# A change to a kernel

A Trainium2 kernel in raw Bass. Each change is traced through the code before it is run; then its result is given, and at the end why.

## The inputs

From the reference program:

~~~python
D_MODEL = 1024
BATCH = 1
SEQ = 256
DEPTH = 2
N_MIXERS = 3
D_FF = 2816
N_SUB = 3
EPS = 1e-6
A_HEADS = 8
A_DK = D_MODEL // A_HEADS
A_DV = D_MODEL // A_HEADS
A_CHUNK = 64
B_HEADS = 8
B_DH = D_MODEL // (2 * B_HEADS)
B_ROT = B_DH // 4
ROPE_THETA = 500000.0
Q_BLOCK = 128
C_WIDTH = 3
N_A = (DEPTH + 2) // N_MIXERS
N_B = (DEPTH + 1) // N_MIXERS
N_C = DEPTH // N_MIXERS
HEAD_DIM = 64
NSA_HEADS = 8
NSA_KV_GROUPS = 2
NSA_HPG = NSA_HEADS // NSA_KV_GROUPS
NSA_WIDTH = NSA_HEADS * HEAD_DIM
KV_WIDTH = NSA_KV_GROUPS * HEAD_DIM
CMP_BLOCK = 32
CMP_STRIDE = 16
CMP_HIDDEN = 128
SEL_BLOCK = 64
SEL_TOPK = 16
WINDOW = 512
GM_GROUPS = 8
GM_CHUNK = 128
GM_WIDTH = GM_GROUPS * HEAD_DIM
N_BRANCH = 2
ROPE_THETA_2 = 10000.0
NEG = -1e30
FORCE = 1e4
IN_SIZES = [NSA_WIDTH, 6 * KV_WIDTH, 3 * NSA_HEADS, 2 * GM_WIDTH, D_MODEL, D_MODEL]
IN_WIDTH = sum(IN_SIZES)
IN_SPLITS = np.cumsum(IN_SIZES)[:-1].tolist()
_drawn_inputs = setup_inputs
def setup_inputs(seed=0):
    out = dict(first_inputs(seed))
    for name, value in second_inputs(seed + 1).items():
        if name != "x":
            out[name + "_2"] = value
    return out
def setup_inputs(seed=0):
    import zlib
    import numpy as np
    out = dict(_drawn_inputs(seed))
    spreads = {}
    factors = {'a_onorm': 4.339,
     'b_qk_g': 5.111,
     'b_subln': 54.256,
     'cmp_pe_2': 52.242,
     'gm_ln_g_2': 61.268,
     'gm_ln_b_2': 69.567,
     'gm_bs_2': 46.308,
     'cmp_w1_2': 3.975,
     'cmp_w2_2': 3.597,
     'ffn_w_in_2': 3.253,
     'ffn_w_out_2': 3.278}
    for name, (base, spread) in spreads.items():
        noise = np.random.default_rng([zlib.crc32(name.encode()), seed]).standard_normal(out[name].shape)
        drawn = base * np.exp(spread * noise) if base else spread * noise
        out[name] = __import__('jax').numpy.asarray(drawn.astype(out[name].dtype))
    for name, factor in factors.items():
        out[name] = (out[name] * factor).astype(out[name].dtype)
    return out
~~~

## The kernel

This version passes the check below. Parts that the changes do not touch are left out, as marked.

~~~python
import math
from contextlib import ExitStack
import concourse.bass as bass
from concourse import mybir
F32 = mybir.dt.float32
F32R = mybir.dt.float32r
I32 = mybir.dt.int32
ACT = mybir.ActivationFunctionType
ALU = mybir.AluOpType
AX = mybir.AxisListType.X
P = 128
S = 256
NT = S // P
D = 1024
ND = D // P
F = 2816
CF = 256
NF = F // CF
PIECE = 2048
RING = 3
ADA_RING = 2
ARENA = 13312
MODS = 9 * ND
EPS = 1e-6
NEG = -1e30
NCMP = (S - 32) // 16 + 1
LAMBDA_INIT = 0.8 - 0.6 * math.exp(-0.3)
TWO_PI = 2.0 * math.pi
PI_A = 6.28125
PI_B = math.floor((TWO_PI - PI_A) * 2 ** 19) / 2 ** 19
PI_C = TWO_PI - PI_A - PI_B
C_ID = 0
C_CAUSAL = C_ID + P
C_TRIL = C_CAUSAL + P
C_SCAN = C_TRIL + P
NLEVEL = 7
C_LEVEL = C_SCAN + 4 * S
C_CMPM = C_LEVEL + NLEVEL * P
C_CMPN = C_CMPM + NT * NCMP
C_COS = C_CMPN + NT * NCMP
C_SIN = C_COS + NT * 32
C_CCOS = C_SIN + NT * 32
C_CSIN = C_CCOS + 32
C_FREQ = C_CSIN + 32
C_END = C_FREQ + 8
N_CONST = 7
N_LATE = 6
class Tally:
    def __init__(self, **credits):
        self.n, self.i, self.per = dict(credits), None, {}
    def next(self, sem, by=1):
        name = label(sem)
        self.n[name] = self.n.get(name, 0) + by
        per = self.per.get(name, 0) if self.i is not None else 0
        return self.i * per + self.n[name] if per else self.n[name]
    def enter(self, i, per):
        self.i, self.per, self.before = i, {label(s): k for s, k in per}, dict(self.n)
    def leave(self, turns):
        for name in self.n:
            before, per = self.before.get(name, 0), self.per.get(name, 0)
            assert self.n[name] - before == per, (name, self.n[name] - before, per)
            self.n[name] = before + turns * per
        self.i, self.per = None, {}
def label(sem):
    return sem if isinstance(sem, str) else sem.name
def bc(ap, shape):
    return ap.broadcast_to(shape)
def build(nc, T, out, upto=99):
    with ExitStack() as ctx:
        def sb(name, shape, dt=F32):
            return ctx.enter_context(nc.sbuf_tensor(name, shape, dt))
        def sem(name):
            return ctx.enter_context(nc.semaphore(name))
        PY = ctx.enter_context(nc.psum_tensor("PY", [P, 4, 512], F32))
        GU = ctx.enter_context(nc.psum_tensor("GU", [P, 2, 512], F32))
        TM = ctx.enter_context(nc.psum_tensor("TM", [P, 2, 512], F32))
        PYt = PY[:, :, :].rearrange("p b (d s) -> p (b d) s", d=2)
        raw = sb("raw", [P, RING, PIECE])
        wH = sb("wH", [P, RING, PIECE], F32R)
        wL = sb("wL", [P, RING, PIECE], F32R)
        ada = sb("ada", [P, ADA_RING, PIECE])
        acc = sb("acc", [P, 512])
        x = sb("x", [P, NT, D])
        xn = sb("xn", [P, NT, D])
        xH = sb("xH", [P, ND, S], F32R)
        xL = sb("xL", [P, ND, S], F32R)
        hH = sb("hH", [P, 2, S], F32R)
        hL = sb("hL", [P, 2, S], F32R)
        sh = sb("sh", [P, 2, NT, CF])
        gB = sb("gB", [P, D])
        cst = sb("cst", [P, C_END])
        rows = sb("rows", [P, 6, P])
        cols = sb("cols", [P, P])
        bT = sb("bT", [P, 4 * MODS])
        mod = sb("mod", [P, 4 * MODS])
        cs = sb("cs", [P, 2 * ND])
        vb = sb("vb", [P, 5 * P])
        posi = sb("posi", [P, NT], I32)
        posf = sb("posf", [P, NT])
        turns_i = sb("turns_i", [P, NT, 8], I32)
        turns_f = sb("turns_f", [P, NT, 8])
        ang = sb("ang", [P, 2, NT, 8])
        wrap = sb("wrap", [P, 2, NT, 8])
        lam = sb("lam", [P, 8])
        ones = sb("ones", [P, 1])
        st = sb("st", [P, 8])
        rstd = sb("rstd", [P, NT])
        scl = sb("scl", [P, ND])
        gcol = sb("gcol", [P, ND])
        M = sb("M", [P, ARENA])
        modf = M[:, 0:2 * D].rearrange("p (t d s) -> p t d s", t=NT, d=ND)
        diag = M[:, 2 * D:2 * D + NT * P].rearrange("p (t s) -> p t s", t=NT)
        PT = PY[:, :, :].rearrange("p (t b) (d s) -> p t (b d) s", t=NT, s=P)
        xH2 = xH[:, :, :].rearrange("p (b d) s -> p b (d s)", d=2)
        xL2 = xL[:, :, :].rearrange("p (b d) s -> p b (d s)", d=2)
        ident = cst[:, C_ID:C_ID + P]
        shf = sh[:, :, :, :].rearrange("p a t f -> p (a t f)")
        k_, q_, b_ = (M[:, n * D:(n + 1) * D] for n in range(3))
        E = [M[:, n * D:(n + 1) * D] for n in (3, 4, 5)]
        att = M[:, 6 * D:7 * D].rearrange("p (h s) -> p h s", s=P)
        attX = M[:, 7 * D:7 * D + 512].rearrange("p (h s) -> p h s", s=P)
        v_ = M[:, 7 * D + 512:9 * D + 512].rearrange("p (t n) -> p t n", t=NT)
        g_ = M[:, 9 * D + 512:11 * D + 512].rearrange("p (t n) -> p t n", t=NT)
        qk_, sq_ = M[:, 0:D], M[:, D:2 * D]
        qT = M[:, 2 * D:4 * D].rearrange("p (h s) -> p h s", s=S)
        kT = M[:, 4 * D:6 * D].rearrange("p (h s) -> p h s", s=S)
        vB = M[:, 6 * D:8 * D].rearrange("p (t n) -> p t n", t=NT)
        p_ = [M[:, n * D:(n + 1) * D].rearrange("p (m s) -> p m s", s=S) for n in (8, 9)]
        a_ = [M[:, (20 + n) * 512:(21 + n) * 512].rearrange("p (h s) -> p h s", s=S) for n in range(2)]
        aT = [M[:, (22 + n) * 512:(23 + n) * 512] for n in range(2)]
        rot = M[:, 24 * 512:25 * 512].rearrange("p (n t g d) -> p n t g d", n=4, t=NT, g=8)
        on_ = [M[:, n * D:(n + 1) * D] for n in range(NT)]
        v2_ = M[:, 0:512].rearrange("p (b t n) -> p b t n", b=2, t=NT)
        qT2 = M[:, 512:1536].rearrange("p (h s) -> p h s", s=S)
        kT2 = M[:, 1536:2560].rearrange("p (b g s) -> p b g s", b=2, g=2)
        kcT = M[:, 2560:2592].rearrange("p (g n) -> p g n", g=2)
        vc_ = M[:, 2592:2720].rearrange("p (g n) -> p g n", g=2)
        gates = M[:, 2720:2768].rearrange("p (t h c b) -> p t h c b", t=NT, h=4, c=2)
        pc_ = M[:, 2768:3008].rearrange("p (c m n) -> p c m n", c=2, n=NCMP)
        pcf = M[:, 2768:3008].rearrange("p (m n) -> p m n", n=NCMP)
        kd_ = M[:, 3072:4096].rearrange("p (b t g c n) -> p b t g c n", b=2, t=NT, g=2, c=2)
        cT_ = M[:, 4096:5120].rearrange("p (j g s) -> p j g s", j=2, g=2)
        w1_ = [M[:, 5120:7168], M[:, 8192:10240]]
        rt_ = M[:, 7168:8192]
        a2_ = [M[:, n:n + D].rearrange("p (m s) -> p m s", s=S) for n in (3072, 4096)]
        aT2 = [M[:, n:n + D] for n in (5120, 6144)]
        yo_ = M[:, 7168:8192].rearrange("p (t n) -> p t n", t=NT)
        u_ = M[:, 8192:9216].rearrange("p (t n) -> p t n", t=NT)
        vg_ = M[:, 9216:10240].rearrange("p (t n) -> p t n", t=NT)
        ws_ = M[:, 10240:11264].rearrange("p (g s) -> p g s", s=P)
        wsT = M[:, 11264:12288]
        ln_ = M[:, 12288:13312].rearrange("p (a n) -> p a n", a=2)
        cd_ = xn[:, 0, :].rearrange("p (t m c n) -> p t m c n", t=NT, m=4, c=2)
        qr_ = xn[:, 1, :].rearrange("p (t n) -> p t n", t=NT)
        y_ = shf.rearrange("p (t n) -> p t n", t=NT)
        sg_ = [ada[:, n, :].rearrange("p (t n) -> p t n", t=NT) for n in range(2)]
        w2_ = sb("w2_", [P, 2, 64])
        peT = sb("peT", [P, 64])
        pec = sb("pec", [P, 2])
        hc_ = sb("hc_", [P, 2, 30])
        kct = rt_[:, 0:256].rearrange("p (n g d) -> p n g d", n=4, g=2)
        kcd = rt_[:, 256:512].rearrange("p (g c n) -> p g c n", g=2, c=2)
        bn_ = sb("bn_", [P, NT, 6])
        mv_ = sb("mv_", [P, NT, 2])
        C_ = lambda at, n: cst[:, at:at + n]
        cos2 = C_(C_COS, NT * 32).rearrange("p (t n) -> p t n", t=NT)
        sin2 = C_(C_SIN, NT * 32).rearrange("p (t n) -> p t n", t=NT)
        stu = sb("stu", [P, 2, 16])
        causal = cst[:, C_CAUSAL:C_CAUSAL + P]
        st8 = sb("st8", [P, 4, 32])
        GUf = GU[:, :, :].rearrange("p b n -> p (b n)")
        PAf = PY[:, 0:2, :].rearrange("p b n -> p (b n)")
        PBf = PY[:, 2:4, :].rearrange("p b n -> p (b n)")
        TMf = TM[:, :, :].rearrange("p b n -> p (b n)")
        s_const = sem("s_const")
        s_in = sem("s_in")
        s_late = sem("s_late")
        s_ones = sem("s_ones")
        s_raw = [sem(f"s_raw{i}") for i in range(RING)]
        s_high = sem("s_high")
        s_split = sem("s_split")
        s_eaten = sem("s_eaten")
        s_ada = [sem(f"s_ada{i}") for i in range(ADA_RING)]
        s_adafree = sem("s_adafree")
        s_direct = sem("s_direct")
        s_acc = sem("s_acc")
        s_modp = sem("s_modp")
        s_dve = sem("s_dve")
        s_act = sem("s_act")
        s_col = sem("s_col")
        s_cs = sem("s_cs")
        s_x = sem("s_x")
        s_ss = sem("s_ss")
        s_var = sem("s_var")
        s_sd = sem("s_sd")
        s_y = sem("s_y")
        s_xn = sem("s_xn")
        s_xt = sem("s_xt")
        s_modf0 = sem("s_modf0")
        s_modf1 = sem("s_modf1")
        s_xh = sem("s_xh")
        s_xl = sem("s_xl")
        s_scl = sem("s_scl")
        s_gcol = sem("s_gcol")
        s_gp = sem("s_gp")
        s_gb = sem("s_gb")
        s_silu = sem("s_silu")
        s_h = sem("s_h")
        s_ht = sem("s_ht")
        s_hh = sem("s_hh")
        s_hl = sem("s_hl")
        s_out = sem("s_out")
        s_readA = sem("s_readA")
        s_readD = sem("s_readD")
        s_key = sem("s_key")
        s_sigq = sem("s_sigq")
        s_ln = sem("s_ln")
        s_expo = sem("s_expo")
        s_decay = sem("s_decay")
        s_z = sem("s_z")
# ... lines 221 to 253 left out
        ONE = dict(ada="ada_w", wi="ffn_wi", wo="ffn_wo")
        TWO = dict(ada="ada_w_2", wi="ffn_w_in_2", wo="ffn_w_out_2")
        LAYERS = [(ONE, 0), (ONE, 1), (TWO, 0), (TWO, 1)]
        ADA_FIRST, ADA_REST = 8, 10
        PHASES = [(l, j) for l in range(4) for j in range(3)][:upto]
        PIECES = [20, 16, 26, 26]
        def ada_turns(l, j):
            if j == 0:
                return l, ADA_FIRST, ADA_REST
            return (l + 1, 0, ADA_FIRST) if l + 1 < len(LAYERS) else (l, 0, 0)
        MIX_CHUNKS = [(512, 512), (0, 512), (1024, 280), (1816, 512), (1304, 512), (2328, 512), (2840, 512),
                      (3352, 512), (3864, 512)]
        block = ctx.enter_context(nc.Block())
        @block.sync
        def _(sp):
            t = Tally()
            def load(view, k0, nk, lo, width):
                slot = t.next("piece") % RING
                sp.wait_ge(s_split, t.next(s_split))
                dst = raw[:, slot, 0:nk * width].rearrange("p (k n) -> p k n", k=nk)
                for q in range(2):
                    sp.dma_start(dst[:, q * nk // 2:(q + 1) * nk // 2, :],
                                 view[:, k0 + q * nk // 2:k0 + (q + 1) * nk // 2, lo:lo + width]
                                 ).then_inc(s_raw[slot], 16)
            def load_up(l, j, c, q):
                names, i = LAYERS[l]
                v = T[names["wi"]][i, j // 2].rearrange("(k p) (two f) -> p k two f", p=P, two=2)
                slot = t.next("piece") % RING
                sp.wait_ge(s_split, t.next(s_split))
                dst = raw[:, slot, :].rearrange("p (k two f) -> p k two f", k=4, two=2)
                for g in range(2):
                    sp.dma_start(dst[:, :, g, :], v[:, 4 * q:4 * q + 4, g, bass.ds(c * CF, CF)]
                                 ).then_inc(s_raw[slot], 16)
            def load_down(l, j, c):
                names, i = LAYERS[l]
                v = T[names["wo"]][i, j // 2].rearrange("(c k p) n -> c p k n", p=P, k=2)
                slot = t.next("piece") % RING
                sp.wait_ge(s_split, t.next(s_split))
                dst = raw[:, slot, :].rearrange("p (k n) -> p k n", k=2)
                for k in range(2):
                    sp.dma_start(dst[:, k, :], v[bass.ds(c, 1), :, k, :].rearrange("c p n -> p (c n)")
                                 ).then_inc(s_raw[slot], 16)
            def load_ada(l, c, q):
                names, i = LAYERS[l]
                v = T[names["ada"]][i].rearrange("(k p) n -> p k n", p=P)
                slot = t.next("ada") % ADA_RING
                sp.wait_ge(s_adafree, t.next(s_adafree))
                sp.dma_start(ada[:, slot, :].rearrange("p (k n) -> p k n", k=4),
                             v[:, 4 * q:4 * q + 4, bass.ds(c * 512, 512)]).then_inc(s_ada[slot], 16)
            def late_constants():
                sp.dma_start(cst[:, P:C_END], T["table"][:, P:C_END]).then_inc(s_late, 16)
                sp.dma_start(posi[:, :], T["positions"][0].rearrange("(t p) -> p t", p=P),
                             allow_slow_non_contiguous=True).then_inc(s_late, 16)
                for at, n, name in ((0, P, "a_onorm"), (P, P, "b_qk_g"), (2 * P, P, "b_subln"),
                                    (3 * P, 2 * P, "b_lam")):
                    sp.dma_start(vb[:, at:at + n], T[name].rearrange(
                        "a n -> (a n)" if len(T[name].shape) == 2 else "a b n -> (a b n)").unsqueeze(0).broadcast_to(
                        [P, n])).then_inc(s_late, 16)
            def ffn(l, j):
                load_up(l, j, 0, 0)
                load_up(l, j, 0, 1)
                if (l, j) == (0, 0):
                    late_constants()
                la, c0, turns = ada_turns(l, j)
                def loop(first, count, with_ada):
                    with sp.Fori(0, count) as i:
                        t.enter(i, [(s_split, 3), ("piece", 3), (s_adafree, 2 * with_ada), ("ada", 2 * with_ada)])
                        load_up(l, j, first + i, 0)
                        if with_ada and (l, j) == (2, 2):
                            sp.wait_ge(s_x, NT * (3 * l + 2))
                        if with_ada:
                            load_ada(la, c0 + i, 0)
                        load_up(l, j, first + i, 1)
                        if with_ada:
                            load_ada(la, c0 + i, 1)
                        load_down(l, j, first + i - 1)
                    t.leave(count)
                if turns:
                    loop(1, turns, 1)
                if turns < NF - 1:
                    loop(1 + turns, NF - 1 - turns, 0)
                load_down(l, j, NF - 1)
            sp.dma_start(rows[0:P, 0, :], T["vec_rows"]).then_inc(s_const, 16)
            sp.dma_start(ident, T["table"][:, C_ID:C_ID + P]).then_inc(s_const, 16)
            for l in range(4):
                sp.dma_start(rows[0:MODS, 1 + l, :], T["ada_b" if l < 2 else "ada_b_2"][l % 2].rearrange(
                    "(r n) -> r n", n=P)).then_inc(s_const, 16)
            sp.dma_start(rows[0:64, 5, :], T["cmp_pe_2"].rearrange("l j (k two) d -> (l j k) (two d)", two=2)
                         ).then_inc(s_const, 16)
            for c in range(ADA_FIRST):
                for q in range(2):
                    load_ada(0, c, q)
                if c == 2:
                    sp.dma_start(x[:, :, :], T["x"][0].rearrange("(t p) d -> p t d", p=P)).then_inc(s_in, 16)
            for l, j in PHASES:
                if j != 1:
                    ffn(l, j)
                elif l == 0:
                    w = T["a_w_in"][0].rearrange("(k p) n -> p k n", p=P)
                    for lo in (D, 0, 2 * D, 2 * D + 512, 3 * D, 3 * D + 512, D + 512, 512):
                        load(w, 0, 4, lo, 512)
                        load(w, 4, 4, lo, 512)
                    w = T["a_w_out"][0].rearrange("(k p) n -> p k n", p=P)
                    for lo in (0, 512):
                        load(w, 0, 4, lo, 512)
                        load(w, 4, 4, lo, 512)
                elif l == 1:
                    for name, halves in (("b_w_in", 6), ("b_w_out", 2)):
                        w = T[name][0].rearrange("(k p) n -> p k n", p=P)
                        for h in range(halves):
                            load(w, 0, 4, h * 512, 512)
                            load(w, 4, 4, h * 512, 512)
                else:
                    i = l - 2
                    sp.wait_ge(s_x, NT * (3 * l - 1))
                    for k in range(2):
                        for two in range(2):
                            sp.dma_start(w1_[k].rearrange("p (l f) -> p l f", f=P)[two * 64:(two + 1) * 64],
                                         T["cmp_w1_2"][i, k].rearrange("(l two) d f -> two d l f", two=2)[two]
                                         ).then_inc(s_w1, 16)
                    sp.dma_start(w2_[:, :, :], T["cmp_w2_2"][i].rearrange("j f d -> f j d")).then_inc(s_w1, 16)
                    sp.dma_start(ws_, T["gm_ws_2"][i].rearrange("g t s -> t g s")).then_inc(s_gm, 16)
                    for k, name in enumerate(("gm_ln_g_2", "gm_ln_b_2")):
                        sp.dma_start(ln_[:, k, :], T[name][i].unsqueeze(0).broadcast_to([P, 512])).then_inc(s_gm, 16)
                    w = T["mix_w_in_2"][i].rearrange("(k p) n -> p k n", p=P)
                    for lo, width in MIX_CHUNKS:
                        load(w, 0, 4, lo, width)
                        load(w, 4, 4, lo, width)
                    for h in range(2):
# ... lines 383 to 388 left out
            if len(PHASES) == 12:
                sp.wait_ge(s_x, NT * 11)
                sp.dma_start(ln_, T["final_g_2"].unsqueeze(0).broadcast_to([P, D])
                             .rearrange("p (a n) -> p a n", a=2)).then_inc(s_late, 16)
            sp.wait_ge(s_x, NT * (len(PHASES) + (len(PHASES) == 12)))
            sp.dma_start(out[0].rearrange("(t p) d -> p t d", p=P), x[:, :, :]).then_inc(s_out, 16)
            sp.wait_ge(s_out, 16)
        @block.scalar
        def _(act):
            t = Tally(done=RING)
            def cut(words=PIECE):
                slot = t.next("piece") % RING
                act.wait_ge(s_raw[slot], t.next(s_raw[slot], 32))
                act.wait_ge(s_eaten, t.next(s_eaten))
                act.activation(wH[:, slot, 0:words], raw[:, slot, 0:words], ACT.Copy).then_inc(s_high, 1)
            def root_table():
                act.activation(st[:, 7:8], ones[:, :], ACT.Sqrt)
            def root(i, first=False):
                if first:
                    act.wait_ge(s_in, 16)
                else:
                    act.wait_ge(s_x, t.next(s_x))
                act.activation(xn[:, i, :], x[:, i, :], ACT.Square, accum_out=st[:, i:i + 1]).then_inc(s_ss, 1)
                act.wait_ge(s_var, t.next(s_var))
                act.activation(st[:, 4 + i:5 + i], st[:, 2 + i:3 + i], ACT.Sqrt).then_inc(s_sd, 1)
# ... lines 414 to 420 left out
                    def high(b):
                        act.activation(xH[:, 2 * b:2 * b + 2, toks], modf[:, i, 2 * b:2 * b + 2, :],
                                       ACT.Copy).then_inc(s_xh, 1)
                    def modulate(b):
                        for d in (2 * b, 2 * b + 1):
                            ins = act.activation(modf[:, i, d, :], PT[:, i, d, :], ACT.Identity,
                                                 bias=mod[:, m + d:m + d + 1], scale=scl[:, d:d + 1])
                        ins.then_inc(s_modf1, 1)
# ... lines 429 to 441 left out
            def silu_gate():
                act.wait_ge(s_eaten, t.next("done", 2))
                act.activation(sh[:, 0, :, :], GU[:, :, 0:CF], ACT.Silu).then_inc(s_silu, 1)
            def hidden_high():
                act.wait_ge(s_ht, t.next(s_ht))
                act.activation(hH[:, :, :].rearrange("p f s -> p (f s)"), TM[:, 0, :], ACT.Copy).then_inc(s_hh, 1)
            def ffn(l, j):
                norm(l, j)
                silu_gate()
                def loop(count):
                    with act.Fori(0, count) as i:
                        t.enter(i, [("piece", 3), (s_eaten, 3), ("done", 3), (s_ht, 1)] + [(s, 32) for s in s_raw])
                        cut()
                        hidden_high()
                        cut()
                        cut()
                        silu_gate()
                        t.next("done")
                    t.leave(count)
# ... lines 461 to 467 left out
            def head_norm(src, dst):
                act.wait_ge(s_o, t.next(s_o))
                act.activation(dst, src, ACT.Square).then_inc(s_sq, 1)
            def head_root(n):
                act.wait_ge(s_hvar, t.next(s_hvar))
                act.activation(st8[:, 1, 0:n], st8[:, 0, 0:n], ACT.Sqrt).then_inc(s_hsd, 1)
            def evacuate(dst, src, func=ACT.Copy):
                act.wait_ge(s_eaten, t.next("done", 2))
                act.activation(dst, src, func).then_inc(s_readA, 1)
            def chained(instruction):
                instruction.then_inc(s_act, 1)
                act.wait_ge(s_act, t.next(s_act))
            def high_out(dst, src):
                act.wait_ge(s_ot, t.next(s_ot))
                act.activation(dst, src, ACT.Copy).then_inc(s_xh, 1)
# ... lines 483 to 520 left out
            def high_bank(b):
                act.wait_ge(s_ot, t.next(s_ot))
                act.activation(xH2[:, b, :], PY[:, b, :], ACT.Copy).then_inc(s_xh, 1)
            def exponentials(u, width):
                act.wait_ge(s_max, t.next(s_max))
                for m in range(4):
                    ins = act.activation(p_[u % 2][:, m, 0:width], p_[u % 2][:, m, 0:width], ACT.Exp,
                                         bias=stu[:, u % 2, m:m + 1], accum_out=stu[:, u % 2, 4 + m:5 + m])
                ins.then_inc(s_exp, 1)
            def weights_out(u, width):
                act.wait_ge(s_at, t.next(s_at))
                act.activation(aT[u % 2][:, 0:width], TM[:, u % 2, 0:width], ACT.Copy).then_inc(s_aT, 1)
# ... lines 533 to 568 left out
            def turned(dst, src):
                act.wait_ge(s_ot, t.next(s_ot))
                act.activation(dst, src, ACT.Copy).then_inc(s_aT, 1)
# ... lines 572 to 636 left out
                cut()
                cut()
                cut()
                cut()
                for b in range(4):
                    high_bank(b)
                cut()
                cut()
                t.next("done", 8)
            act.wait_ge(s_col, 1)
            act.activation(cs[:, :], TM[:, 0, 0:2 * ND], ACT.Silu).then_inc(s_cs, 1)
            for n, (l, j) in enumerate(PHASES):
                for _ in range(3):
                    cut()
                if j != 1:
                    ffn(l, j)
                elif l == 0:
                    hgrn()
                elif l == 1:
                    diff()
                else:
                    nsa(l)
            if len(PHASES) == 12:
                for i in range(NT):
                    root(i)
        @block.vector
        def _(dve):
            t = Tally(done=RING)
            def chained(instruction):
                instruction.then_inc(s_dve, 1)
                dve.wait_ge(s_dve, t.next(s_dve))
            def cut(words=PIECE):
                slot = t.next("piece") % RING
                dve.wait_ge(s_high, t.next(s_high))
                dve.tensor_tensor(wL[:, slot, 0:words], raw[:, slot, 0:words], wH[:, slot, 0:words],
                                  ALU.subtract).then_inc(s_split, 1)
            def ada_products(l, q, direct=0):
                slot = t.next("ada") % ADA_RING
                dve.wait_ge(s_ada[slot], t.next(s_ada[slot], 16))
                for k in range(4 - direct):
                    w = ada[:, slot, k * 512:(k + 1) * 512]
                    c = cs[:, (l // 2) * ND + 4 * q + k:(l // 2) * ND + 4 * q + k + 1]
                    if q == 0 and k == 0:
                        ins = dve.tensor_scalar(acc[:, :], w, c, None, ALU.mult)
                    else:
                        ins = dve.scalar_tensor_tensor(acc[:, :], w, c, acc[:, :], ALU.mult, ALU.add)
                    chained(ins)
                if direct:
                    dve.wait_ge(s_direct, t.next(s_direct))
                dve.sem_inc(s_adafree, 1)
                if q == 1:
                    dve.sem_inc(s_acc, 1)
            def ada_store(l, c, bank=TM[:, 1, :]):
                dve.wait_ge(s_modp, t.next(s_modp))
                at = l * MODS + 4 * c
                chained(dve.tensor_tensor(mod[:, bass.ds(at, 4)], bank[:, 0:4], bT[:, bass.ds(at, 4)], ALU.add))
            def root(i):
                dve.wait_ge(s_ss, t.next(s_ss))
                dve.tensor_scalar(st[:, 2 + i:3 + i], st[:, i:i + 1], 1.0 / D, EPS, ALU.mult, ALU.add
                                  ).then_inc(s_var, 1)
                dve.wait_ge(s_sd, t.next(s_sd))
                chained(dve.reciprocal(rstd[:, i:i + 1], st[:, 4 + i:5 + i]))
            def columns(l, j):
                m = (3 * l + j) * 3 * ND
                g = 2 * ND + (3 * l + j) * ND
                factor = 0.5 if j != 1 else 1.0
                gate = mod[:, m + 2 * ND:m + 3 * ND]
                if l < 2:
                    chained(dve.tensor_scalar(gcol[:, :], gate, 1.0, factor, ALU.add, ALU.mult))
                else:
                    chained(dve.tensor_scalar(gcol[:, :], gate, factor, None, ALU.mult))
                dve.tensor_copy(shf.rearrange("p (d n) -> p d n", n=P),
                                bc(gcol[:, :].unsqueeze(2), [P, ND, P])).then_inc(s_gcol, 1)
                dve.scalar_tensor_tensor(scl[:, :], mod[:, m + ND:m + 2 * ND], 1.0, cols[:, g:g + ND],
                                         ALU.add, ALU.mult).then_inc(s_scl, 1)
                dve.wait_ge(s_scl, t.next(s_scl))
            def gated_output(i):
                chained(dve.tensor_tensor(xn[:, i, :], PY[:, 2 * i:2 * i + 2, :].rearrange("p b n -> p (b n)"),
                                          gB[:, :], ALU.mult))
            def add_output(i):
                dve.tensor_tensor(x[:, i, :], x[:, i, :], xn[:, i, :], ALU.add).then_inc(s_x, 1)
            def boundary(l, j, pieces):
                m = (3 * l + j) * 3 * ND
                columns(l, j)
                if pieces:
                    dve.wait_ge(s_gb, t.next(s_gb))
                    dve.wait_ge(s_y, t.next(s_y))
                    gated_output(0)
# ... lines 725 to 746 left out
            def hidden():
                dve.wait_ge(s_silu, t.next(s_silu))
                dve.tensor_tensor(sh[:, 1, :, :], sh[:, 0, :, :], GU[:, :, CF:2 * CF], ALU.mult).then_inc(s_h, 1)
            def hidden_low():
                dve.wait_ge(s_hh, t.next(s_hh))
                dve.tensor_tensor(hL[:, :, :].rearrange("p f s -> p (f s)"), TM[:, 0, :],
                                  hH[:, :, :].rearrange("p f s -> p (f s)"), ALU.subtract).then_inc(s_hl, 1)
            def ffn(l, j):
                hidden()
                la, c0, turns = ada_turns(l, j)
                def loop(count, with_ada):
                    with dve.Fori(0, count) as i:
                        per = [("piece", 3), (s_high, 3), (s_silu, 1), (s_hh, 1)]
                        if with_ada:
                            per += [("ada", 2), (s_dve, 9), (s_modp, 1)] + [(s, 16) for s in s_ada]
                        t.enter(i, per)
                        cut()
                        if with_ada:
                            ada_products(la, 0)
                            ada_products(la, 1)
                        hidden_low()
                        cut()
# ... lines 769 to 778 left out
            def head_norm(src, groups, width, spread, sq):
                dve.wait_ge(s_sq, t.next(s_sq))
                chained(dve.tensor_reduce(st8[:, 2, 0:groups], sq, AX, ALU.add))
                dve.tensor_scalar(st8[:, 0, 0:groups], st8[:, 2, 0:groups], 1.0 / width, EPS,
                                  ALU.mult, ALU.add).then_inc(s_hvar, 1)
                dve.wait_ge(s_hsd, t.next(s_hsd))
                chained(dve.reciprocal(st8[:, 3, 0:groups], st8[:, 1, 0:groups]))
                chained(dve.tensor_tensor(spread, src, bc(st8[:, 3, 0:groups].unsqueeze(2), [P, groups, width]),
                                          ALU.mult))
            def low_out(dst, src, high):
                dve.wait_ge(s_xh, t.next(s_xh))
                dve.tensor_tensor(dst, src, high, ALU.subtract).then_inc(s_xl, 1)
# ... lines 791 to 809 left out
            def decayed(n, e):
                m = 1 << (n - 1)
                dve.wait_ge(s_decay, t.next(s_decay))
                e4, q4, k4 = (a.rearrange("p (g two m) -> p g two m", two=2, m=m) for a in (e, q_, k_))
                dve.tensor_tensor(e4[:, :, 1, :], e4[:, :, 1, :], q4[:, :, 1, :], ALU.mult)
                dve.tensor_tensor(e4[:, :, 0, :], e4[:, :, 0, :], k4[:, :, 0, :], ALU.mult).then_inc(s_z, 1)
# ... lines 816 to 870 left out
            def low_bank(b):
                dve.wait_ge(s_xh, t.next(s_xh))
                dve.tensor_tensor(xL2[:, b, :], PY[:, b, :], xH2[:, b, :], ALU.subtract).then_inc(s_xl, 1)
# ... lines 874 to 898 left out
            def mask_and_max(u, tile, banks):
                dve.wait_ge(s_score, t.next(s_score))
                src, dst, width = banks.rearrange("p (m s) -> p m s", s=S), p_[u % 2], P * (tile + 1)
                if tile:
                    dve.tensor_scalar(dst[:, :, 0:P], src[:, :, 0:P], 0.125, None, ALU.mult)
                dve.scalar_tensor_tensor(dst[:, :, tile * P:width], src[:, :, tile * P:width], 0.125,
                                         bc(causal.unsqueeze(1), [P, 4, P]), ALU.mult, ALU.add).then_inc(s_scored, 1)
                dve.wait_ge(s_scored, t.next(s_scored))
                chained(dve.tensor_reduce(stu[:, u % 2, 8:12], dst[:, :, 0:width], AX, ALU.max))
                dve.tensor_scalar(stu[:, u % 2, 0:4], stu[:, u % 2, 8:12], -1.0, None, ALU.mult).then_inc(s_max, 1)
# ... lines 909 to 924 left out
            def rotate(x1, x2, cos, sin, y1, y2, tmp):
                dve.tensor_tensor(tmp[0], x1, cos, ALU.mult)
                dve.tensor_tensor(tmp[1], x2, sin, ALU.mult)
                dve.tensor_tensor(tmp[2], x2, cos, ALU.mult)
                chained(dve.tensor_tensor(tmp[3], x1, sin, ALU.mult))
                dve.tensor_tensor(y1, tmp[0], tmp[1], ALU.subtract)
                return dve.tensor_tensor(y2, tmp[2], tmp[3], ALU.add)
            def diff():
# ... lines 933 to 937 left out
                for c in range(4):
# ... lines 939 to 941 left out
                    head_norm(banks.rearrange("p (g n) -> p g n", n=64), 16, 64, q16,
                              sq_.rearrange("p (g n) -> p g n", n=64))
                    dve.sem_inc(s_readD, 1)
                    g = vb[:, P + (c // 2) * 64:P + (c // 2 + 1) * 64]
                    chained(dve.tensor_tensor(q16, q16, bc(g.unsqueeze(1), [P, 16, 64]), ALU.mult))
# ... lines 947 to 970 left out
            def keys_rotated(src, branch):
                x4 = src.rearrange("p t (g n) -> p t g n", g=2)
                shape, d = [P, NT, 2, 32], kd_[:, branch]
                tmp = [rt_[:, n * P:(n + 1) * P].rearrange("p (t g n) -> p t g n", t=NT, g=2) for n in range(4)]
                chained(rotate(x4[:, :, :, 0:32], x4[:, :, :, 32:64], bc(cos2.unsqueeze(2), shape),
                               bc(sin2.unsqueeze(2), shape), d[:, :, :, 0, 0:32], d[:, :, :, 0, 32:64], tmp))
                return dve.tensor_copy(d[:, :, :, 1, :], d[:, :, :, 0, :])
# ... lines 978 to 991 left out
            def nsa(l):
# ... lines 993 to 999 left out
                dve.wait_ge(s_on, t.next(s_on))
                dve.sem_inc(s_readD, 1)
                cut(4 * 280)
                cut(4 * 280)
# ... lines 1004 to 1013 left out
                dve.wait_ge(s_on, t.next(s_on))
                dve.sem_inc(s_readD, 1)
                cut()
                cut()
# ... lines 1018 to 1021 left out
                dve.wait_ge(s_on, t.next(s_on))
                dve.sem_inc(s_readD, 1)
                cut()
                cut()
# ... lines 1026 to 1104 left out
                        mask_and_max(u + 1, (u + 1) // 4, PBf if u % 2 else PAf)
                    gated(u, u // 4)
                t.next(s_at, 2)
                low_out(xL[:, 0:4, :].rearrange("p d s -> p (d s)"), PBf, xH[:, 0:4, :].rearrange("p d s -> p (d s)"))
                cut()
                cut()
                for h in range(2):
                    cols_h = slice(h * 512, (h + 1) * 512)
                    dve.wait_ge(s_eaten, t.next("done", 14 if h == 0 else 2))
                    dve.tensor_tensor(xn[:, :, cols_h], GU[:, :, :], sg_[0][:, :, cols_h], ALU.mult)
                    chained(dve.tensor_tensor(y_, PY[:, 0:2, :], sg_[1][:, :, cols_h], ALU.mult))
                    dve.tensor_tensor(xn[:, :, cols_h], xn[:, :, cols_h], y_, ALU.add).then_inc(s_merged, 1)
                    dve.wait_ge(s_merged, t.next(s_merged))
                    if h == 0:
                        cut()
                        cut()
                for b in range(4):
                    low_bank(b)
                cut()
                cut()
                t.next(s_readA, 7)
            def out_norm(tile):
                by_head = lambda a: a.rearrange("p (g n) -> p g n", n=P)
                head_norm(by_head(GUf), 8, P, by_head(on_[tile]), by_head(xn[:, 0, :]))
                dve.sem_inc(s_readD, 1)
                dve.tensor_tensor(by_head(on_[tile]), by_head(on_[tile]), bc(vb[:, 2 * P:3 * P].unsqueeze(1),
                                  [P, 8, P]), ALU.mult).then_inc(s_on, 1)
            dve.memset(ones[:, :], 1.0).then_inc(s_ones, 1)
            dve.sem_inc(s_split, RING)
            dve.sem_inc(s_adafree, ADA_RING)
            dve.wait_ge(s_cs, 1)
            chained(dve.tensor_copy(cols[:, :], TM[:, 0, 0:P]))
            chained(dve.tensor_copy(peT[:, :], TM[:, 0, P:P + 64]))
            dve.wait_ge(s_col, 2)
            chained(dve.tensor_copy(bT[:, :], TM[:, 1, 0:4 * MODS]))
            for c in range(ADA_FIRST):
                ada_products(0, 0, 1)
                ada_products(0, 1, 2)
                ada_store(0, c, GU[:, c % 2, :])
            pieces = 0
            for n, (l, j) in enumerate(PHASES):
                cut()
                cut()
                boundary(l, j, pieces)
                if j != 1:
                    ffn(l, j)
                elif l == 0:
                    hgrn()
                elif l == 1:
                    diff()
                else:
                    nsa(l)
                pieces = 3 * NF if j != 1 else PIECES[l] - (22 if l > 1 else 0)
            dve.wait_ge(s_gb, t.next(s_gb))
            dve.wait_ge(s_y, t.next(s_y))
            gated_output(0)
            add_output(0)
            dve.wait_ge(s_eaten, t.next("done", pieces))
            gated_output(1)
            add_output(1)
            if len(PHASES) == 12:
                dve.wait_ge(s_late, 16 * (N_LATE + 1))
                fg = ln_.rearrange("p a n -> p (a n)")
                for i in range(NT):
                    root(i)
                    dve.scalar_tensor_tensor(x[:, i, :], x[:, i, :], rstd[:, i:i + 1], fg, ALU.mult, ALU.mult
                                             ).then_inc(s_x, 1)
        @block.tensor
        def _(pe):
            t = Tally(s_split=RING)
            def times_three(outs, aH, aL, wh, wl, first, last):
                n = len(outs)
                for i in range(n):
                    pe.matmul(outs[i], aH, wh[i], start=first, stop=False)
                for i in range(n):
                    pe.matmul(outs[i], aH, wl[i], start=False, stop=False)
                for i in range(n):
                    ins = pe.matmul(outs[i], aL, wh[i], start=False, stop=last)
                return ins
            def gate_broadcast():
                pe.wait_ge(s_gcol, t.next(s_gcol))
                for d in range(ND):
                    ins = pe.matmul(TM[:, d // 4, (d % 4) * P:(d % 4 + 1) * P], shf[:, d * P:(d + 1) * P], ident,
                                    start=True, stop=True)
                ins.then_inc(s_gp, 1)
            def turn_x(i):
                pe.wait_ge(s_xn, t.next(s_xn))
                for d in range(ND):
                    ins = pe.matmul(PT[:, i, d, :], x[:, i, d * P:(d + 1) * P], diag[:, i, :], start=True, stop=True)
                    if d % 4 == 3:
                        ins.then_inc(s_xt, 1)
            def norm_and_first():
                gate_broadcast()
                turn_x(0)
                slots = [t.next("piece") % RING for _ in range(2)]
                pe.wait_ge(s_split, t.next(s_split, 2))
                for i in range(NT):
# ... lines 1202 to 1206 left out
                        ins = times_three([GU[:, i, :]], xH[:, d, toks], xL[:, d, toks], [wH[:, slot, b]],
                                          [wL[:, slot, b]], d == 0, d == ND - 1)
                        if i == 1 and d % 4 == 3:
                            ins.then_inc(s_eaten, 1)
                        if i == 0 and d == 5:
                            turn_x(1)
                pe.wait_ge(s_gb, t.next(s_gb))
            def up(q):
                by_token([GU[:, i, :] for i in range(NT)], q)
            def turn_hidden():
                for i in range(NT):
                    for f in range(2):
                        ins = pe.transpose(TM[:, 0, f * S + i * P:f * S + (i + 1) * P],
                                           sh[:, 1, i, f * P:(f + 1) * P], ident)
                ins.then_inc(s_ht, 1)
            def down(first, last):
                slot = t.next("piece") % RING
                pe.wait_ge(s_split, t.next(s_split))
                pe.wait_ge(s_hl, t.next(s_hl))
                for i in range(NT):
                    for f in range(2):
                        a = slice(i * P, (i + 1) * P)
                        halves = [slice(f * D + h * 512, f * D + (h + 1) * 512) for h in range(2)]
                        ins = times_three([PY[:, 2 * i + h, :] for h in range(2)], hH[:, f, a], hL[:, f, a],
                                          [wH[:, slot, b] for b in halves], [wL[:, slot, b] for b in halves],
                                          first and f == 0, last and f == 1)
                    if last and i == 0:
                        ins.then_inc(s_y, 1)
                ins.then_inc(s_eaten, 1)
            def ada_sums(bank=TM[:, 1, :], fresh=True):
                pe.wait_ge(s_acc, t.next(s_acc))
                for k in range(4):
                    ins = pe.matmul(bank[:, k:k + 1], acc[:, k * P:(k + 1) * P], ones[:, :], start=fresh, stop=True,
                                    skip_group_check=not fresh)
                ins.then_inc(s_modp, 1)
            def ada_direct(c, q, tiles):
                slot = t.next("ada") % ADA_RING
                pe.wait_ge(s_ada[slot], t.next(s_ada[slot], 16))
                for k in tiles:
                    for n in range(4):
                        w = ada[:, slot, k * 512 + n * P:k * 512 + (n + 1) * P]
                        ins = pe.matmul(GU[:, c % 2, n:n + 1], w, cs[:, 4 * q + k:4 * q + k + 1],
                                        start=(q == 0 and k == tiles[0] and n == 0), stop=False,
                                        skip_group_check=True)
                ins.then_inc(s_direct, 1)
            def ffn(l, j):
                norm_and_first()
                def turn(with_ada, first=False):
                    pe.wait_ge(s_h, t.next(s_h))
                    up(0)
                    turn_hidden()
                    up(1)
                    if with_ada:
                        ada_sums()
                    down(first, False)
                def loop(count, with_ada):
                    with pe.Fori(0, count) as i:
                        t.enter(i, [("piece", 3), (s_split, 3), (s_h, 1), (s_hl, 1), (s_acc, int(with_ada))])
                        turn(with_ada)
                    t.leave(count)
                turns = ada_turns(l, j)[2]
                turn(turns > 0, True)
                if turns:
                    loop(turns - 1, True)
                rest = NF - 1 - max(turns, 1)
                if rest:
                    loop(rest, False)
                pe.wait_ge(s_h, t.next(s_h))
                turn_hidden()
                down(False, True)
            def by_token(banks, q, width=512, tiles=(0, ND - 1), end=False):
                slot = t.next("piece") % RING
                pe.wait_ge(s_split, t.next(s_split))
                for i in range(NT):
                    for k in range(4):
                        d = 4 * q + k
                        a, b = slice(i * P, (i + 1) * P), slice(k * width, (k + 1) * width)
                        ins = times_three([banks[i]], xH[:, d, a], xL[:, d, a], [wH[:, slot, b]], [wL[:, slot, b]],
                                          d == tiles[0], d == tiles[1])
                    if end and i == 0:
                        ins.then_inc(s_y, 1)
                ins.then_inc(s_eaten, 1)
            def by_channel(banks, q):
                slot = t.next("piece") % RING
                pe.wait_ge(s_split, t.next(s_split))
                for k in range(4):
# ... lines 1293 to 1302 left out
            def project(q, h):
                by_token([PY[:, 2 * i + h, :] for i in range(NT)], q, end=(q == 1 and h == 1))
            def hgrn():
# ... lines 1306 to 1310 left out
                A, B = [GU[:, i, :] for i in range(NT)], [PY[:, i, :] for i in range(NT)]
# ... lines 1312 to 1366 left out
            def scores(u, tile, keys, heads, queries=qT):
                banks = (PBf if u % 2 == 0 else PAf).rearrange("p (m s) -> p m s", s=S)
                if u > 1:
                    pe.wait_ge(s_scored, t.next(s_scored))
                for n, h in enumerate(heads):
                    for c in range(2):
                        r = slice(c * 64, (c + 1) * 64)
                        ins = pe.matmul(banks[:, 2 * c + n, 0:P * (tile + 1)], queries[r, h, tile * P:(tile + 1) * P],
                                        keys(h)[r, 0:P * (tile + 1)], start=True, stop=True)
                ins.then_inc(s_score, 1)
            def turn_weights(u, tile, maps):
                pe.wait_ge(s_a, t.next(s_a))
                for h in range(2):
                    for k in range(tile + 1):
                        n = h * (tile + 1) + k
                        ins = pe.transpose(TM[:, u % 2, n * P:(n + 1) * P], a_[u % 2][:, h, k * P:(k + 1) * P], ident)
                ins.then_inc(s_at, 1)
            def diff():
                norm_and_first()
                A, B = [GU[:, i, :] for i in range(NT)], [PY[:, i, :] for i in range(NT)]
# ... lines 1387 to 1437 left out
            def turn_tiles(dst, src):
                for d in range(4):
                    for i in range(NT):
                        ins = pe.transpose(dst[:, d * S + i * P:d * S + (i + 1) * P], src(i, d), ident)
                ins.then_inc(s_ot, 1)
            def nsa(l):
                norm_and_first()
                A, B = [GU[:, i, :] for i in range(NT)], [PY[:, i, :] for i in range(NT)]
                def chunk(banks, width=512):
                    for q in range(2):
                        by_token([b[:, 0:width] for b in banks], q, width)
# ... lines 1449 to 1562 left out
                for h in range(2):
                    if h:
                        pe.wait_ge(s_merged, t.next(s_merged))
                    by_token(A, 0, tiles=(0, 3))
                    by_token(B, 1, tiles=(4, 7))
                pe.wait_ge(s_merged, t.next(s_merged))
                for d in range(ND):
# ... lines 1570 to 1574 left out
                for h in range(2):
                    for q in range(2):
                        project(q, h)
            pe.sem_inc(s_eaten, RING)
            pe.wait_ge(s_ones, 1)
            pe.wait_ge(s_const, N_CONST * 16)
# ... lines 1581 to 1624 left out
_INS = ["x", "positions", "ada_w", "ada_b", "ffn_wi", "ffn_wo", "a_w_in", "a_w_out", "a_onorm", "b_w_in", "b_w_out",
# ... lines 1626 to 1628 left out
def kernel(**inputs):
# ... lines 1630 to 1638 left out
    for name, a in given.items():
        arrays[f"in_{name}"] = a
        tensors[name] = nc.dram_tensor(f"in_{name}", a.shape, mybir.dt.from_np(a.dtype), kind="ExternalInput").ap()
    out = nc.dram_tensor("out", (1, S, D), F32, kind="ExternalOutput").ap()
# ... lines 1643 to 1646 left out
~~~

## The check

Each version is built for the chip and then run in the instruction-level simulator with its race detector on. The run must end, and the outputs must be finite and agree with the reference within bounds. A version can fail by a data race, a semaphore race, a deadlock, NaN or inf, wrong values, a read of memory that it has not written, or a refusal by the build. The simulator fills memory that was never written with NaN and refuses most reads of bytes that still belong to an earlier tile.

## Change 1, to the kernel above

~~~diff
--- before.py
+++ after.py
@@ -19,6 +19,7 @@
 PIECE = 2048
 RING = 3
 ADA_RING = 2
+START_RING = 5
 ARENA = 13312
 MODS = 9 * ND
 EPS = 1e-6
@@ -110,6 +111,7 @@
         M = sb("M", [P, ARENA])
         modf = M[:, 0:2 * D].rearrange("p (t d s) -> p t d s", t=NT, d=ND)
         diag = M[:, 2 * D:2 * D + NT * P].rearrange("p (t s) -> p t s", t=NT)
+        start_ = [M[:, ARENA - (n + 1) * PIECE:ARENA - n * PIECE] for n in range(START_RING)]
         PT = PY[:, :, :].rearrange("p (t b) (d s) -> p t (b d) s", t=NT, s=P)
         xH2 = xH[:, :, :].rearrange("p (b d) s -> p b (d s)", d=2)
         xL2 = xL[:, :, :].rearrange("p (b d) s -> p b (d s)", d=2)
@@ -181,6 +183,8 @@
         s_split = sem("s_split")
         s_eaten = sem("s_eaten")
         s_ada = [sem(f"s_ada{i}") for i in range(ADA_RING)]
+        s_start = [sem(f"s_start{i}") for i in range(START_RING)]
+        s_startfree = sem("s_startfree")
         s_adafree = sem("s_adafree")
         s_direct = sem("s_direct")
         s_acc = sem("s_acc")
@@ -293,6 +297,15 @@
                 for k in range(2):
                     sp.dma_start(dst[:, k, :], v[bass.ds(c, 1), :, k, :].rearrange("c p n -> p (c n)")
                                  ).then_inc(s_raw[slot], 16)
+            def load_start(c, q):
+                n = t.next("start")
+                slot = n % START_RING
+                if n > START_RING:
+                    sp.wait_ge(s_startfree, n - START_RING)
+                sp.dma_start(start_[slot].rearrange("p (k n) -> p k n", k=4),
+                             T["ada_w"][0].rearrange("(k p) n -> p k n", p=P)[:, 4 * q:4 * q + 4,
+                                                                              c * 512:(c + 1) * 512]
+                             ).then_inc(s_start[slot], 16)
             def load_ada(l, c, q):
                 names, i = LAYERS[l]
                 v = T[names["ada"]][i].rearrange("(k p) n -> p k n", p=P)
@@ -342,8 +355,8 @@
                          ).then_inc(s_const, 16)
             for c in range(ADA_FIRST):
                 for q in range(2):
-                    load_ada(0, c, q)
-                if c == 2:
+                    load_start(c, q)
+                if c == 4:
                     sp.dma_start(x[:, :, :], T["x"][0].rearrange("(t p) d -> p t d", p=P)).then_inc(s_in, 16)
             for l, j in PHASES:
                 if j != 1:
@@ -670,22 +683,30 @@
                 dve.wait_ge(s_high, t.next(s_high))
                 dve.tensor_tensor(wL[:, slot, 0:words], raw[:, slot, 0:words], wH[:, slot, 0:words],
                                   ALU.subtract).then_inc(s_split, 1)
-            def ada_products(l, q, direct=0):
+            def start_products(q, direct):
+                slot = t.next("start") % START_RING
+                dve.wait_ge(s_start[slot], t.next(s_start[slot], 16))
+                products(0, q, start_[slot], 4 - direct)
+                dve.wait_ge(s_direct, t.next(s_direct))
+                dve.sem_inc(s_startfree, 1)
+                if q == 1:
+                    dve.sem_inc(s_acc, 1)
+            def ada_products(l, q):
                 slot = t.next("ada") % ADA_RING
                 dve.wait_ge(s_ada[slot], t.next(s_ada[slot], 16))
-                for k in range(4 - direct):
-                    w = ada[:, slot, k * 512:(k + 1) * 512]
+                products(l, q, ada[:, slot, :], 4)
+                dve.sem_inc(s_adafree, 1)
+                if q == 1:
+                    dve.sem_inc(s_acc, 1)
+            def products(l, q, piece, tiles):
+                for k in range(tiles):
+                    w = piece[:, k * 512:(k + 1) * 512]
                     c = cs[:, (l // 2) * ND + 4 * q + k:(l // 2) * ND + 4 * q + k + 1]
                     if q == 0 and k == 0:
                         ins = dve.tensor_scalar(acc[:, :], w, c, None, ALU.mult)
                     else:
                         ins = dve.scalar_tensor_tensor(acc[:, :], w, c, acc[:, :], ALU.mult, ALU.add)
                     chained(ins)
-                if direct:
-                    dve.wait_ge(s_direct, t.next(s_direct))
-                dve.sem_inc(s_adafree, 1)
-                if q == 1:
-                    dve.sem_inc(s_acc, 1)
             def ada_store(l, c, bank=TM[:, 1, :]):
                 dve.wait_ge(s_modp, t.next(s_modp))
                 at = l * MODS + 4 * c
@@ -1138,8 +1159,8 @@
             dve.wait_ge(s_col, 2)
             chained(dve.tensor_copy(bT[:, :], TM[:, 1, 0:4 * MODS]))
             for c in range(ADA_FIRST):
-                ada_products(0, 0, 1)
-                ada_products(0, 1, 2)
+                start_products(0, 1)
+                start_products(1, 2)
                 ada_store(0, c, GU[:, c % 2, :])
             pieces = 0
             for n, (l, j) in enumerate(PHASES):
@@ -1240,11 +1261,11 @@
                                     skip_group_check=not fresh)
                 ins.then_inc(s_modp, 1)
             def ada_direct(c, q, tiles):
-                slot = t.next("ada") % ADA_RING
-                pe.wait_ge(s_ada[slot], t.next(s_ada[slot], 16))
+                slot = t.next("start") % START_RING
+                pe.wait_ge(s_start[slot], t.next(s_start[slot], 16))
                 for k in tiles:
                     for n in range(4):
-                        w = ada[:, slot, k * 512 + n * P:k * 512 + (n + 1) * P]
+                        w = start_[slot][:, k * 512 + n * P:k * 512 + (n + 1) * P]
                         ins = pe.matmul(GU[:, c % 2, n:n + 1], w, cs[:, 4 * q + k:4 * q + k + 1],
                                         start=(q == 0 and k == tiles[0] and n == 0), stop=False,
                                         skip_group_check=True)
~~~

### Trace

1. Hunks in order.
- Constant `START_RING = 5`.
- `start_`: five 2048-word views of `M`, counted down from `ARENA`.
- New semaphores `s_start[0..4]` and `s_startfree`.
- SP gains `load_start`, which fills `start_[slot]` from `ada_w[0]`.
- The SP prologue uses `load_start`. The `x` load moves from after c=2 to after c=4.
- DVE: `ada_products` splits into `start_products`, `ada_products` and the shared `products`.
- The DVE prologue calls `start_products(0, 1)` and `start_products(1, 2)`.
- PE: `ada_direct` reads `start_` and waits on `s_start`. Its GU banks are unchanged.

2. Ranges. For n=0..4, `M[:, ARENA - (n + 1) * PIECE:ARENA - n * PIECE]` gives 11264–13312, 9216–11264, 7168–9216, 5120–7168 and 3072–5120. The views are disjoint and inside the arena. `modf` covers 0–2048 and `diag` 2048–2304, so the first norm can write both while pieces still land. No SBUF is added. The six extra semaphores join about fifty named in print plus the rings; 33 declaration lines are left out, and the Trainium skill gives 256 per core.

3. Slots. `t.next("start")` yields 1..16 on SP, so the slots run 1,2,3,4,0,1,…,1. DVE and PE each count the same name once per (c, q), so piece 1 is slot 1 on all three engines, piece 5 slot 0, piece 16 slot 1. DVE and PE both wait on `s_start[slot]` at 16, 32, 48, and 64 for slot 1.

4. Can a DMA overwrite a piece still being read? Piece 6 waits `s_startfree >= 1`, piece 10 waits 5, piece 16 waits 11. DVE increments once per piece, in order, after `products` and `dve.wait_ge(s_direct, t.next(s_direct))`. `sem_inc` alone would not prove that the products completed, but every product goes through `chained`, which waits on `s_dve`. PE's reads are covered because `ins.then_inc(s_direct, 1)` sits on its last matmul, and the Trainium skill's TensorE page says matmuls complete in program order. Both readers are therefore done before the refill.

5. Can two DMAs in flight share one `s_start`? The second DMA on slot 1 is issued only after piece 1 is freed, which follows both engines' waits for 16. The DMA page's warning about partial increments from two transfers filling one count does not apply. `s_startfree` has one incrementer, DVE, and one waiter, SP.

6. Does the deeper ring let PE overrun a GU bank? `ada_direct(c+2, 0, …)` restarts bank c%2, which `ada_store(0, c, GU[:, c % 2, :])` reads.
- With the two-slot ring, piece 2c+5 needed piece 2c+3 free, that is (c+1, 0), which DVE releases after storing c. That ring supplied an order.
- Now piece 2c+5 needs only piece 2c free, that is (c−1, 1), which comes before the store of c. For c=0, piece 5 needs no wait at all. The DMA no longer protects the bank.

7. Another chain may close step 6. `ada_sums` starts with `pe.wait_ge(s_acc, t.next(s_acc))`. DVE's increment of `s_acc` for c+1 follows `start_products(1, 2)` of c+1, hence follows the chained `ada_store` of c. If PE issues direct, direct, sums for each c, then direct(c+2, 0) stands behind sums(c+1), which needs `s_acc = c+2`, so the store of c is already complete. Numbers for c=0: direct(2,0) follows sums(1), which waits for `s_acc >= 2`; DVE posts the second increment only after storing chunk 0. Bank 0 is safe. The PE loop that calls these lies among the omitted lines 1581–1624. A loop that issued direct(c+2) ahead of sums(c+1) would lose the order, but nothing printed shows that.

8. Is `acc` safe? DVE's first product of c+1 overwrites it after `ada_store(c)` waited on `s_modp`, which is attached to the last matmul of sums(c). PE has read `acc` by then.

9. Does the prologue stall? The first five loads wait for nothing. `x` is issued after piece 10, which needs five frees, and neither `start_products` nor `ada_direct` reads `x`. The last load needs 11 frees. `load_up` then uses the `s_split` credits. No wait cycles back to the load that SP holds: the free it waits for needs, on DVE, only DMA already issued and PE, and PE's `ada_sums` needs DVE only for earlier products.

10. What happens to the old ring? `load_ada` now starts at count 0 rather than 16. SP waits `s_adafree` at 1 and 2 against the two credits from `dve.sem_inc(s_adafree, ADA_RING)`, then at 3, 4 and on, as DVE frees. Slot parity is the same on SP and DVE, since 16 was even. Each `s_ada` begins at 16 on DVE, matching the first DMA. In `Tally.leave`, names first seen inside the loop use `before.get(name, 0)`. Per trip: "ada" 2, each `s_ada` 16, `s_dve` 4+4+1 = 9, as declared. PE's loop declares nothing for "ada" or `s_ada`, and `ada_direct` is outside it.

11. Do the first loads into `ada` meet another reader? They are issued in the (0,0) ffn loop; the prologue no longer touches `ada`. In print its other use is `sg_`, in the third-kind mixers, and SP still waits on `s_x` before (2,2). Parts of nsa are left out and are not guessed at.

12. Do later users of `M` collide with the start pieces? The mixers write above 3072 from phase j=1. DVE passes all sixteen `start_products`, with PE's reads waited for, before its first `boundary`. The phase (0,0) output and `s_x` depend on that DVE stream. All start DMAs have been consumed by then.

13. Operand legality and values. `start_` is F32, as `ada` was. Matmul stationary slices are [P, 128], and `cs` gives one column. Each DMA covers 128 partitions by 4 by 512 with the same DRAM columns as `load_ada(0, c, q)`. Every byte of a slot is written before reading. Products take tiles 0..2, then 0..1; PE takes the rest from its unchanged `tiles` argument. The sums keep their meaning.

14. Forecast. No fault follows from the printed lines. The riskiest access is PE's restart of GU bank c%2 now that the ring reaches five pieces ahead; `pe.wait_ge(s_acc, t.next(s_acc))` in `ada_sums` closes it under the plain per-chunk order. For the refill of `start_`, `sp.wait_ge(s_startfree, n - START_RING)` closes the reuse. The version is expected to pass, the main doubt being the omitted PE loop.

Verdict before the run: it passes the check (chance of passing: 84 in 100).

### Result

The version passed the check.

## Why change 1 passed

A near version failed with a data race:

~~~text
RaceCondition: Single-core race (core 0)
READ(M) without proper synchronization with prior op WRITE(M) that updates s_start0 to 32, but this READ only waited on s_start0 >= 16. The prior op is SDMA packets on HWDGE queue of SP (qSPDynamicHW) engines 0,1,2,3,4,5,6,7,8,9,10,11,12,13,14,15 (#12 on engine 0).
Prior Instruction I-65 :  SP DMACopy wait:S[s_startfree]>=1 out=[dt.float32@M_set+11264:[[13312, 128], [512, 4], [1, 512]]] in=[dt.float32@in_ada_w_set+4719616:[[9216, 128], [1179648, 4], [1, 512]]] queue=qSPDynamicHW mode=Copy oob_is_err=True cce_op=AluOpType.bypass single_packet=False ant_dge_precooked=True  update:S[s_start0]+=16
[cut]
~~~

From that version to this one:

~~~diff
--- before.py
+++ after.py
@@ -299,11 +299,12 @@
                                  ).then_inc(s_raw[slot], 16)
             def load_start(c, q):
-                n = 2 * c + q
-                if n >= START_RING:
-                    sp.wait_ge(s_startfree, n - START_RING + 1)
-                sp.dma_start(start_[n % START_RING].rearrange("p (k n) -> p k n", k=4),
+                n = t.next("start")
+                slot = n % START_RING
+                if n > START_RING:
+                    sp.wait_ge(s_startfree, n - START_RING)
+                sp.dma_start(start_[slot].rearrange("p (k n) -> p k n", k=4),
                              T["ada_w"][0].rearrange("(k p) n -> p k n", p=P)[:, 4 * q:4 * q + 4,
                                                                               c * 512:(c + 1) * 512]
-                             ).then_inc(s_start[n % START_RING], 16)
+                             ).then_inc(s_start[slot], 16)
             def load_ada(l, c, q):
                 names, i = LAYERS[l]
~~~

The break that the near version shows was in the slot number, which three engines compute separately. In this version each takes it from a `Tally` counter: `n = t.next("start")` on SP, `slot = t.next("start") % START_RING` on DVE and PE. All run 1, 2, 3, 4, 0, 1, so `sp.wait_ge(s_startfree, n - START_RING)` holds the refill of a slot until that slot's own readers are done.

The near version numbered SP from 0 with `n = 2 * c + q`, while the readers still began at 1. Its sixth load, n=5, goes to slot 0 and waits `s_startfree >= 1`. That first increment frees the readers' first piece, slot 1; slot 0 is their fifth. The message agrees: `M_set+11264` is `start_[0]`, the source offset 4719616 is 4·1179648 + 2·512, hence c=2, q=1, and the write takes `s_start0` to 32 while the read waited for 16. Whether that read is PE's or DVE's is not in the cut message. The first pieces would likely also be mismatched, since readers open with slot 1, which held (0, 1); not run to a value check.

The rule comes from the code and the message: a free count protects a slot only if the count that the refill waits for covers the last readers of that same slot; here writer and readers number pieces alike, so it does.

On a chip. No chip run of this version is shown, and a pass in the simulator leaves that open.

The trace in hindsight. Step 3 decided it: slots 1, 2, 3, 4, 0 on all three engines, and step 4 then tied each refill to the right free count; both recount correctly. Step 2's "about fifty named in print" is off: the printed declarations hold 44 single semaphores, and printed uses name 16 more; 256 still leaves room. Step 7 rests on the left-out PE loop, as it says, and steps 11 and 12 on partly left-out mixers. The pass reports no race on the GU banks in the simulator, but does not show which unseen order supplies it. Step 14 ranks the GU restart as riskiest; the near run shows slot numbering also broke easily, a point step 3 had already closed.

To carry over. When a change adds a ring whose producer and consumers each count slots, run every engine's counter from its first value, and check that the free count a refill waits for belongs to the last readers of that same slot.
